# A change to a kernel

A Trainium2 kernel in raw Bass. Each change is traced through the code before it is run; then its result is given, and at the end why.

## The inputs

From the reference program:

~~~python
D_MODEL = 1024
BATCH = 1
SEQ = 1024
DEPTH = 1
DEC_BATCH = 8
DEC_SEQ = 4
PAST_LEN = 1024
PAGE_SIZE = 128
MIX_WIDTH = D_MODEL
GLA_WIDTH = MIX_WIDTH // 2
GLA_HEADS = 4
GLA_DV = GLA_WIDTH // GLA_HEADS
GLA_DK = GLA_DV // 2
GLA_KEY = GLA_HEADS * GLA_DK
GLA_GATE_RANK = 16
GLA_GATE_TAU = 16.0
GLA_CHUNK = 64
DSA_WIDTH = MIX_WIDTH - GLA_WIDTH
DSA_HEADS = 8
DSA_HEAD_DIM = DSA_WIDTH // DSA_HEADS
DSA_KV_HEADS = 2
DSA_KV_WIDTH = DSA_KV_HEADS * DSA_HEAD_DIM
IDX_HEADS = 4
IDX_DIM = 64
TOPK_MAX = 256
Q_BLOCK = 128
N_GROUPS = 4
EXPERTS_PER_GROUP = 4
N_EXPERTS = N_GROUPS * EXPERTS_PER_GROUP
TOP_K_IN_GROUP = 2
D_EXPERT = 256
EPS = 1e-6
IN_SIZES = (GLA_KEY, GLA_KEY, GLA_WIDTH, GLA_GATE_RANK, GLA_WIDTH,
            DSA_WIDTH, DSA_KV_WIDTH, DSA_KV_WIDTH, IDX_HEADS * IDX_DIM, IDX_DIM, IDX_HEADS)
IN_TOTAL = sum(IN_SIZES)
kernel_name = "hymba_gla_dsa_hmoe_adaln_step"
_gather_rows = jax.vmap(lambda a, i: a[i])
~~~

The reference program's inputs, by name, type and shape:

~~~text
x_prompt: float32 [1, 1024, 1024]
x_sample: float32 [8, 4, 1024]
cache_k: float32 [1, 80, 128, 2, 64]
cache_v: float32 [1, 80, 128, 2, 64]
cache_idx_k: float32 [1, 80, 128, 64]
state_gla: float32 [1, 8, 4, 64, 128]
page_table: int32 [8, 8]
c_prompt: float32 [1, 1024]
c_sample: float32 [8, 1024]
w_ada: float32 [1, 1024, 6144]
b_ada: float32 [1, 6144]
norm1_g: float32 [1, 1024]
w_in: float32 [1, 1024, 2644]
w_gla_gate2: float32 [1, 16, 256]
b_gla_gate: float32 [1, 256]
gla_norm_g: float32 [1, 128]
w_out: float32 [1, 1024, 1024]
norm2_g: float32 [1, 1024]
w_route_group: float32 [1, 1024, 4]
b_route_group: float32 [1, 4]
w_route_expert: float32 [1, 1024, 16]
b_route_expert: float32 [1, 16]
w_exp_gate: float32 [1, 16, 1024, 256]
w_exp_up: float32 [1, 16, 1024, 256]
w_exp_down: float32 [1, 16, 256, 1024]
final_norm_g: float32 [1024]
~~~

## The kernel

This version passes the check below. Parts that the changes do not touch are left out, as marked.

~~~python
from contextlib import ExitStack
import numpy as np
import concourse.bass as bass
from concourse import mybir
F32 = mybir.dt.float32
F16 = mybir.dt.float16
BF16 = mybir.dt.bfloat16
U16 = mybir.dt.uint16
I32 = mybir.dt.int32
ALU = mybir.AluOpType
ACT = mybir.ActivationFunctionType
AX = mybir.AxisListType
P = 128
D = 1024
KT = D // P
SEQ = 1024
NSEQ = 8
DT = 4
NS = NSEQ * DT
NT = SEQ // P
TILES = NT + 1
TOK = SEQ + NS
PAGES = 8
PAST = PAGES * P
LS = PAST + NS
# ... lines 26 to 31 left out
HD = 64
GQ = 4
TOPK = 256
# ... lines 35 to 37 left out
BLOCKS = (2 * TOK - NE) // BLK + NE
# ... lines 39 to 43 left out
BIG = 1e30
# ... lines 45 to 49 left out
HIGH_BITS, LOW_BITS = 15, 16
# ... lines 51 to 56 left out
def constants():
    s, t = np.arange(P)[:, None], np.arange(P)[None, :]
    n = np.arange(NS)
    same = n[:, None] // DT == n[None, :] // DT
    block_start = BLK * np.array([STREAM * (2 * (j % 2) + half) + j // 2 for half in range(2) for j in range(STEPS)])
    parts = {
        "ident": (s == t),
        "s_le_t": (s <= t),
        "future": BIG * (t > s),
        "s_lt_t": (s < t),
        "ones": np.ones((P, P)),
        "samp_rows": np.concatenate([(s == DT * (4 * half + t // 32) + t % DT) for half in range(2)], axis=1),
        "sel4": (s % NS == np.arange(NS)[None, :]),
        "samp_s_le_t": np.pad(same & (n[:, None] <= n[None, :]), ((0, P - NS), (0, 0))),
        "samp_hidden": np.pad(BIG * ~(same & (n[None, :] <= n[:, None])), ((0, P - NS), (0, 0))),
        "seq_row": np.pad(n[:, None] // DT == np.arange(NSEQ)[None, :], ((0, P - NS), (0, 0))),
        "inter_rows": np.concatenate([(s % 32 < 2 * DT) & (s % 32 // DT == half) & (n[None, :] == DT * (4 * of_set + s // 32) + s % DT)
# ... lines 74 to 76 left out
        "token_no": (P * np.arange(TILES)[None, :] + s) * (P * np.arange(TILES)[None, :] + s < TOK),
# ... lines 78 to 107 left out
INDEX_JOBS = [(i, s0, min(512, P * (i + 1) - s0)) for i in range(TOPK // P, NT) for s0 in range(0, P * (i + 1), 512)]
class Own:
    def __init__(self, engine, sem):
        self.engine, self.sem, self.n = engine, sem, 0
    def did(self, instruction):
        instruction.then_inc(self.sem, 1)
        self.n += 1
        return self.n
    def wait(self, n=None):
        self.engine.wait_ge(self.sem, self.n if n is None else n)
def hybrid_decoder_step(nc, place, a, a_out):
    jobs, first_gla, first_gr, first_dq = projections()
    n_jobs = len(jobs)
    job_of = {j: n for n, j in enumerate(jobs)}
    first_gqk = job_of["gqk_part", 0, 0]
    n_gqk = job_of["gv", 0, 0] - first_gqk
    m_dram = nc.dram_tensor("adaln_rows", (1 + NSEQ, 6 * D), F32, kind="Internal").ap()
    h2_dram = nc.dram_tensor("h2_rows", (TOK, D), F32, kind="Internal").ap()
    y_of_slot = nc.dram_tensor("y_of_slot", (SLOTS, D), F32, kind="Internal").ap()
    with ExitStack() as ctx:
        def sb(name, shape, dt=F32):
            return ctx.enter_context(nc.sbuf_tensor(name, shape, dt))
        def sem(name):
            return ctx.enter_context(nc.semaphore(name))
# ... lines 132 to 135 left out
        def K(name, r=P):
            at, w = place[name]
            return const[0:r, at:at + w]
# ... lines 139 to 151 left out
        marks = sb("marks", [P, 2, LS], U16)
        REP, HT, W, KS, G = 0, 7168, 15616, 23808, 38208
# ... lines 154 to 168 left out
        h_t = at(HT, KT, TOK)
# ... lines 170 to 173 left out
        dk_t = at(KS + 2304, TOK)
        ik_t = at(KS + 3360, TOK)
        iq_t = at(KS + 4416, 2, TOK)
        ik_rows = at(KS + 6528, TILES, HD)
        glr_t = at(KS + 7104, TOK)
# ... lines 179 to 183 left out
        score = [at(mask_at[i], P * (i + 1)) for i in range(NT)] + [at(mask_at[NT], LS)]
# ... lines 185 to 198 left out
        gq_t = at(G, 2, TOK)
        gk_t = at(G + 2112, 2, TOK)
        b_t = at(G + 4224, 2, TOK)
        gv = at(G + 6336, TILES, GW)
        tmp_t = at(REP + 4096, 2, TOK)
        reset16 = mem[:, REP + 6208:REP + 6208 + TOK // 2].bitcast(F16)
        attn_g = at(REP, 2, H_GLA, P)
        k_rows = at(REP + 1024, 2, 2, P)
# ... lines 207 to 260 left out
        s_top = sem("s_topk_steps")
# ... lines 262 to 264 left out
        q_own = at(REP + 4096, NSEQ, 2, 32)
        inter_rows = at(KS + 7104, 2, 2 * DV)
        k_own = at(REP + 4608, NSEQ, 2 * P, r=NS)
        state_in = at(G + 4224, NSEQ, 2, DV)
        dq_t = at(G, GQ, TOK)
        mix_t = at(HT, KT, TOK)
# ... lines 271 to 304 left out
        def at16(offset, *shape):
            n = int(np.prod(shape))
            v = at(offset, (n + 1) // 2).bitcast(F16)[:, 0:n]
# ... lines 308 to 357 left out
        top_t = sb("top_t", [P, 7], I32)
        top_try = sb("top_try", [P, 7], I32)
        top_keep = sb("top_keep", [P, 7], I32)
        top_keep_f = sb("top_keep_f", [P, 7])
        top_low = sb("top_low", [P, 7])
        top_try_low = sb("top_try_low", [P, 7])
        top_count = sb("top_count", [P, 7])
        top_want = sb("top_want", [P, 7])
        top_sign = sb("top_sign", [P, 7])
        top_cut = sb("top_cut", [P, 7])
# ... lines 368 to 375 left out
        s_mix_g_t = sem("s_mix_g_t")
# ... lines 377 to 383 left out
        s_experts_known = sem("s_experts_known")
        s_h2_turned = sem("s_h2_turned")
        s_h2 = sem("s_h2")
        s_gate_up = sem("s_gate_up")
        s_down = sem("s_down")
        s_y_ready = sem("s_y_ready")
# ... lines 390 to 395 stand in the diff
        s_state = sem("s_state")
        s_states_out = sem("s_states_out")
        s_state_samp = sem("s_state_samp")
        s_mix_g = sem("s_mix_g")
        s_rep2_loaded = sem("s_rep2_loaded")
# ... lines 401 to 415 left out
        s_masks = sem("s_masks")
# ... lines 417 to 469 left out
        turns = [(k, slot, b) for k, (pair, n) in enumerate(groups) for slot in range(2) for b in range(pair[slot] + 1)]
# ... lines 471 to 480 left out
        TOP_STEPS = HIGH_BITS * (TILES - 2 + 5) + 1 + LOW_BITS * (TILES - 2 + 4)
# ... lines 482 to 489 left out
        def load_pages(engine, b, found, name, to, loaded):
            cache = a[name][0]
            for p, page in enumerate(found[b]):
# ... lines 493 to 496 left out
        def _(sp):
# ... lines 498 to 503 left out
            def load_ada(n_pass, ring, between=lambda k: None):
                at_c = slice(n_pass * ADA_W, (n_pass + 1) * ADA_W)
                for k in range(KT + 1):
                    between(k)
                    n = n_pass * (KT + 1) + k
# ... lines 509 to 553 left out
            sp.wait_ge(s_top, TOP_STEPS)
# ... lines 555 to 568 left out
            sp.wait_ge(s_mix_g_t, TILES)
# ... lines 570 to 580 left out
            def load_gate_up(j, half, e, needed):
                for n, name in enumerate(("w_exp_gate", "w_exp_up")):
# ... lines 583 to 622 left out
        def _(pool):
            own = Own(pool, s_own_pool)
            def rep_rows(dst, chunk, loaded):
                c = slice(chunk * D, (chunk + 1) * D)
                pool.dma_start(dst[:, 0, :], m_dram[0:1, c].to_broadcast([P, D])).then_inc(loaded, 16)
                for t in range(DT):
                    pool.dma_start(dst[t:NS:DT, 1, :], m_dram[1:1 + NSEQ, c]).then_inc(loaded, 16)
# ... lines 630 to 638 left out
            for half in range(2):
                of_rows = lambda x: x.rearrange("p (q h t) -> p q h t", q=4, t=DT)[:, :, 0:GQ, :]
                own.did(pool.tensor_tensor(of_rows(iw_spread[:, half, :]), of_rows(K("samp_rows", NS)[:, half * P:(half + 1) * P]),
                                           iw[0:NS, NT, :].unsqueeze(1).unsqueeze(3).to_broadcast([NS, 4, GQ, DT]), ALU.mult))
# ... lines 643 to 655 left out
            own.did(pool.memset(reset16[:, 0:SEQ:P], 0.0))
            own.did(pool.memset(reset16[:, SEQ:TOK:DT], 0.0))
            own.did(pool.memset(score[1][:, 0:P], 0.0))
            own.did(pool.tensor_copy(score[0], K("future")))
            own.did(pool.tensor_copy(score[1][:, P:2 * P], K("future")))
# ... lines 661 to 665 left out
                    pool.dma_start(m_dram[:, n * ADA_W + c * ADA_C:n * ADA_W + (c + 1) * ADA_C],
                                   ada_m1[QUAD * c:QUAD * c + 1 + NSEQ, :]).then_inc(s_ada_stored[n - 1], 16)
            pool.memset(state[:, :, :], 0.0).then_inc(s_pool_prepared, 1)
            pool.wait_ge(s_gate_dve, GQ_READY)
            own.did(pool.memset(q_own[:, :, :, :], 0.0))
            own.wait()
# ... lines 672 to 683 stand in the diff
                pool.dma_start(a_out["gla_state_prompt"][0, 0, 2 * j:2 * j + 2].rearrange("a k v -> (a k) v"), state[:, j, :]).then_inc(s_states_out, 16)
            pool.wait_ge(s_state_samp, 1)
            for j in range(2):
                pool.dma_start(a_out["gla_state_sample"][0, :, 2 * j:2 * j + 2].rearrange("b a k v -> (a k) b v"), state_in[:, :, j, :]).then_inc(s_states_out, 16)
            pool.wait_ge(s_proj, job_of["gr", NT, 0] + 1)
            load_pages(nc.gpsimd, RING - 1, found, "cache_k", near_pages, s_kp)
            pool.wait_ge(s_top, TOP_STEPS)
# ... lines 691 to 696 left out
            for n in range(2):
                for g in range(GQ):
                    head = (n * GQ + g) * DT
                    last = pool.tensor_copy(dq_samp[n * HD:(n + 1) * HD, :, head:head + DT],
                                            dq_t[n * HD:(n + 1) * HD, g, SEQ:TOK].rearrange("p (b t) -> p b t", t=DT))
            last.then_inc(s_dq_samp, 1)
# ... lines 703 to 714 left out
            pool.tensor_copy(lt16, K("s_lt_t"))
            pool.tensor_copy(ones16, K("ones"))
            pool.tensor_copy(place16, K("place_no"))
            pool.tensor_copy(block16, K("block_start"))
            pool.tensor_copy(token16, K("token_no")).then_inc(s_pool_prepared, 1)
# ... lines 720 to 744 left out
            for i in range(TILES):
                r = rows(i)
                for n, y in enumerate((y_a, y_b)):
# ... lines 748 to 752 left out
        def _(pe):
            ident = K("ident")
# ... lines 755 to 762 left out
            def ada_products(ring, n_pass, k):
                n = n_pass * (KT + 1) + k
                slot = n % len(ring)
                pe.wait_ge(s_ada[slot], 16 * (n // len(ring) + 1))
                for c in range(4):
                    w = ring[slot][0:P if k < KT else 1, c * ADA_C:(c + 1) * ADA_C]
                    x = c_t[:, k, :] if k < KT else K("ones", 1)[:, 0:QUAD]
                    mm = pe.matmul(psum[QUAD * c:QUAD * (c + 1), ADA_BANK[n_pass], :], x, w, start=(k == 0), stop=(k == KT))
# ... lines 771 to 787 left out
            def project(n):
# ... lines 789 to 801 left out
                if kind in ("gv", "gr") and i == NT:
                    pe.wait_ge(s_evac, job_of[f"{kind}_part", 0, 0] + 1)
                    mm = pe.matmul(bank[0:NS, :], K("sel4"), samp_part, start=True, stop=True)
                elif kind in ("gqk", "dq") and c == 2:
                    pe.wait_ge(s_evac, job_of[f"{kind}_part", 0, 0] + 1)
                    mm = pe.matmul(bank[:, 0:NS], samp_part[:, i * P:(i + 1) * P], K("sel4"), start=True, stop=True)
                elif kind.endswith("_part"):
# ... lines 809 to 813 left out
                    for k in range(KT):
                        g = slice(QUAD * (k % 4), QUAD * (k % 4) + QUAD)
                        mm = pe.matmul(bank[g, :], h_t[:, k, SEQ:TOK], w[:, k, :], start=(k < 4), stop=(k >= 4))
                elif kind in ("tm_dsa", "gv", "gr"):
                    parts = {"tm_dsa": [(w_dsa, 0, 256, 0), (w_dsa, C_IK - C_DKV, HD + GQ, 256)],
                             "gv": [(w_slot[1], 0, 512, 0)], "gr": [(w_slot[0], 0, 512, 0)]}[kind]
                    for w, c0, width, to in parts:
                        for k in range(KT):
                            mm = pe.matmul(bank[0:rows(i), to:to + width], h_t[:, k, cols(i)], w[:, k, c0:c0 + width],
                                           start=(k == 0), stop=(k == KT - 1))
                elif kind == "iq_samp":
                    for k in range(KT):
                        mm = pe.matmul(bank[0:NS, 0:GQ * HD], h_t[:, k, SEQ:TOK], w_dsa[:, k, C_IQ - C_DKV:C_IK - C_DKV],
# ... lines 827 to 866 left out
            def index_job(job):
                i, s0, width = INDEX_JOBS[job]
                for h in range(GQ):
# ... lines 870 to 873 left out
                    pe.matmul(psum[:, 4 + h, 0:width], iq_t[half, h // 2, cols(i)], ik_t[half, s0:s0 + width],
# ... lines 875 to 883 left out
            def own_logits():
                pe.wait_ge(s_ixs_relu, IQ_TURNED)
                for of_set in range(2):
                    mm = pe.matmul(psum[:, 3, (2 + of_set) * NS:(3 + of_set) * NS],
                                   iq_own[0:HD, SET * of_set:SET * (of_set + 1), :].rearrange("p b r -> p (b r)"), ik_t[0:HD, SEQ:TOK],
# ... lines 889 to 924 left out
            for c, (t0, n_t) in enumerate(TOKEN_CHUNKS):
                for of_set in range(2):
                    mm = pe.matmul(psum[0:NS, (4, 5, 7)[c], 0:n_t], iw_set[:, of_set, :], relu_samp[:, of_set, t0:t0 + n_t],
                                   start=(of_set == 0), stop=(of_set == 1))
            mm.then_inc(s_ixs_sum, 1)
            slices = [(n_pass, k) for n_pass in (1, 2) for k in range(KT + 1)]
            for n in range(first_gla, first_gqk):
# ... lines 932 to 938 stand in the diff
            pe.wait_ge(s_ada_m, 3)
            pe.wait_ge(s_score, NT - 2 + 1)
            half_of = lambda h: slice(DK * (h % 2), DK * (h % 2) + DK)
            pe.wait_ge(s_gate_dve, GK_READY)
            pe.wait_ge(s_gate_dve, GQ_READY)
            for c in range(TILES):
# ... lines 945 to 947 left out
                for h in HEADS_BY_HALF:
                    if h == 1:
                        own.wait()
                    mm = pe.matmul(psum[0:r, 2 + c % 2, h * r:(h + 1) * r], gk_t[half_of(h), h // 2, at_c], gq_t[half_of(h), h // 2, at_c],
# ... lines 952 to 955 left out
                if c >= 1:
                    pe.wait_ge(s_gla_k_kept, c)
# ... lines 958 to 961 left out
                if ("dq", c - GQ, 0) in job_of and c - GQ >= 0:
                    project(job_of["dq", c - GQ, 0])
                if c == NT - 1:
                    project(job_of["gr_part", 0, 0])
                pe.wait_ge(s_attn_masked, c + 1)
# ... lines 967 to 973 stand in the diff
                            for b in range(4 * of_set, 4 * of_set + 4):
                                mm = pe.matmul(psum[32 * (b % 4):32 * (b % 4) + 32, 3, (of_set * 2 + j) * DV:(of_set * 2 + j + 1) * DV],
                                               q_own[:, b, j, :], state_in[:, b, j, :], start=True, stop=True)
                    mm.then_inc(s_inter, 1)
                if c >= 2:
                    pe.wait_ge(s_o_kept, c - 1)
                if c < NT:
                    for h in HEADS_BY_HALF:
# ... lines 982 to 985 left out
                        mm = pe.matmul(o, gq_t[half_of(h), h // 2, at_c], state_mid[half_of(h), h // 2, :], start=False, stop=True)
                        if h == 2:
                            own.did(mm)
                else:
                    pe.wait_ge(s_inter_kept, 1)
                    o = psum[0:r, 5 + c % 2, :]
                    for half in range(2):
                        for of_set in range(2):
                            of_rows = K("inter_rows")[:, (of_set * 2 + half) * NS:(of_set * 2 + half + 1) * NS]
# ... lines 995 to 1000 left out
                if c < NT:
                    pe.wait_ge(s_gla_k_kept, c + 1)
                    if c >= 1:
                        pe.wait_ge(s_state, c)
                    for h in range(H_GLA):
                        mm = pe.matmul(psum[half_of(h), 7, (h // 2) * DV:(h // 2 + 1) * DV], k_rows[:, c % 2, h // 2, half_of(h)],
                                       gv[:, c, h * DV:(h + 1) * DV], start=True, stop=True)
                    mm.then_inc(s_kv, 1)
# ... lines 1009 to 1014 stand in the diff
                        for h in range(H_GLA):
                            o = (b % 2) * 2 * DV + (h // 2) * DV
                            mm = pe.matmul(psum[half_of(h), bank, o:o + DV], k_own[:, b, (h // 2) * P + (h % 2) * DK:(h // 2) * P + (h % 2) * DK + DK],
                                           gv[0:NS, NT, h * DV:(h + 1) * DV], start=True, stop=True)
                    mm.then_inc(s_kv, 1)
# ... lines 1020 to 1054 left out
            def turn_mix_g(i):
                r = rows(i)
                pe.wait_ge(s_mix_g, i + 1)
                if i >= 2:
                    pe.wait_ge(s_mix_g_t, i - 1)
                for k in range(4):
# ... lines 1061 to 1070 stand in the diff
                    pe.matmul(psum[:, 4 + 2 * half + c, :], visible, score[NT][0:NS, c * 512:(c + 1) * 512], start=False, stop=True)
# ... lines 1072 to 1077 stand in the diff
                    t = pe.transpose(psum[:, 4 + 2 * half + p // 4, (p % 4) * P:(p % 4 + 1) * P], p_samp[:, half, p * P:(p + 1) * P], ident)
                t = pe.transpose(psum[0:NS, 2 + half, 0:P], p_samp[:, half, PAST:LS], ident)
                t.then_inc(s_p_samp_turned, 1)
            def score_pair(u):
                i, g, _, _ = unit_of(u)
                _, slot, second, _ = units[u]
# ... lines 1084 to 1130 left out
            def out_products():
                pe.wait_ge(s_row_min, len(units))
                pe.wait_ge(s_w_out_loaded, 48)
                for c in range(2):
                    for k in range(KT):
                        g = slice(QUAD * (k % 4), QUAD * (k % 4) + QUAD)
                        mm = pe.matmul(psum[g, 2 + c, :], mix_t[:, k, SEQ:TOK], w_out[:, k, c * 512:(c + 1) * 512], start=(k < 4), stop=(k >= 4))
                mm.then_inc(s_out_part, 1)
            for m, (k, slot, b) in enumerate(turns):
# ... lines 1140 to 1153 left out
            def out_project(i):
# ... lines 1155 to 1159 left out
                for c in range(2):
                    if i == NT:
                        mm = pe.matmul(psum[0:r, 2 * (i % 2) + c, :], K("sel4"), out_part[:, c, :], start=True, stop=True)
# ... lines 1163 to 1267 left out
        def _(act):
# ... lines 1269 to 1277 left out
            def keep_ada(n_pass, m):
                act.wait_ge(s_ada_used, (n_pass + 1) * (KT + 1))
                if n_pass == 2:
                    act.wait_ge(s_ada_stored[0], 64)
                act.activation(m, psum[:, (2, 2, 3)[n_pass], :], copy).then_inc(s_ada_m, 1)
            act.wait_ge(s_const, 48)
            act.wait_ge(s_ss, 2)
            for g in range(TILES // 3):
# ... lines 1286 to 1291 left out
                own.did(act.activation(rstd[:, at_g], ss[:, at_g], ACT.Ln, scale=1.0 / D, bias=K("eps")))
# ... lines 1293 to 1297 left out
            for k in range(MOD_DVE, KT):
                last = act.activation(h_t[:, k, 0:SEQ], h_t[:, k, 0:SEQ], ACT.Identity, scale=gain1_t[:, k, 0:1], bias=shift1_t[:, k, 0:1])
            last.then_inc(s_h_t, 1)
            def keep(n):
# ... lines 1302 to 1317 left out
                elif kind == "gqk":
                    if i < 2:
                        k = act.activation(gq_t[:, i, t0:t0 + n_t], bank[:, 0:n_t], copy, scale=DK ** -0.5)
# ... lines 1321 to 1349 left out
            def relu_job(job):
                i, s0, width = INDEX_JOBS[job]
                for h in range(GQ):
# ... lines 1353 to 1356 left out
                    act.activation(relu_out[:, h, 0:width], psum[:, 4 + h, 0:width], ACT.Relu, scale=HD ** -0.5).then_inc(s_relu, 1)
            def keep_queries():
                act.wait_ge(s_ixs, IQ_TURNED)
                act.activation(iw_set, psum[:, 3, 0:2 * NS].rearrange("p (s t) -> p s t", s=2), copy)
                for h in range(GQ):
                    kept = act.activation(iq_own[:, :, h * DT:(h + 1) * DT], psum[:, 2, h * NS:(h + 1) * NS].rearrange("p (b t) -> p b t", b=NSEQ), copy)
# ... lines 1363 to 1392 left out
            act.activation(tmp_t, tmp_t, ACT.Ln, bias=K("one")).then_inc(s_gate_act, 1)
# ... lines 1394 to 1396 left out
            sums = tmp_t[:, :, 0:SEQ].rearrange("p j (c t) -> p j c t", t=P)
            act.activation(e_mid, sums[:, :, :, P // 2 - 1], ACT.Exp, scale=1 / TAU)
            act.activation(e_last, sums[:, :, :, P - 1], ACT.Exp, scale=1 / TAU)
            act.activation(e_seq, tmp_t[:, :, SEQ + DT - 1:TOK:DT], ACT.Exp, scale=1 / TAU)
# ... lines 1401 to 1415 left out
            def rstd_gla(i):
                r = rows(i)
                own.wait(squared[i])
                act.activation(rstd_g[0:r, i, :], ss_g[0:r, i, :], ACT.Sqrt, scale=1.0 / DV, bias=K("eps", r)).then_inc(s_rstd_g, 1)
            for c in range(TILES):
# ... lines 1421 to 1424 left out
                act.activation(k_rows[0:r, c % 2, :, :], psum[0:r, 4, 0:2 * P].rearrange("p (j k) -> p j k", j=2), copy).then_inc(s_gla_k_kept, 1)
# ... lines 1426 to 1436 left out
                    own.wait(squared[-1])
                for h in range(H_GLA):
                    n = own.did(act.activation(squares[0:r, h * DV:(h + 1) * DV], psum[0:r, 5 + c % 2, h * DV:(h + 1) * DV], ACT.Square, accum_out=ss_g[0:r, c, h:h + 1]))
                squared.append(n)
                act.activation(gv[0:r, c, :], psum[0:r, 5 + c % 2, :], copy).then_inc(s_o_kept, 1)
# ... lines 1442 to 1448 stand in the diff
            for b in range(NSEQ):
                act.wait_ge(s_k_pages_turned, b + 1)
                if b >= SET:
                    act.wait_ge(s_k_seq_used, 1)
                turned = psum[:, 0:2, :] if b % 2 else psum[:, 2:4, :]
                act.activation(k_seq_t[:, b % SET, :].rearrange("p (c n) -> p c n", c=2), turned, copy).then_inc(s_k_seq_t, 1)
            def keep_mix_g(i):
                r = rows(i)
                act.wait_ge(s_mix_g_turned, i + 1)
# ... lines 1458 to 1471 stand in the diff
                act.wait_ge(s_p_samp_turned, half + 1)
                act.activation(p_samp_t[:, half, 0:PAGES, :].rearrange("p (c k) r -> p c (k r)", c=2), psum[:, 4 + 2 * half:6 + 2 * half, :], copy)
                act.activation(p_samp_t[0:NS, half, PAGES, :], psum[0:NS, 2 + half, 0:P], copy).then_inc(s_p_samp_t, 1)
            act.wait_ge(s_p_inv, 1)
            for half in range(2):
                act.wait_ge(s_o_samp, half + 1)
                act.activation(o_samp[:, half, :], psum[:, 4 + 2 * half, 0:P], copy, scale=p_sum[:, 2 * half:2 * half + 1]).then_inc(s_o_samp_rows, 1)
            for half in range(2):
                act.wait_ge(s_v_pages_used, half + 1)
                for n in range(2):
                    of_head = psum[n * HD:(n + 1) * HD, 5 + 2 * half, 0:P].rearrange("p (b n g t) -> p n g b t", b=SET, n=2, g=GQ)[:, n]
                    at_tokens = slice(SEQ + half * SET * DT, SEQ + (half + 1) * SET * DT)
                    for g in range(GQ):
                        kept = act.activation(mix_t[n * HD:(n + 1) * HD, 4 + g, at_tokens].rearrange("p (b t) -> p b t", t=DT), of_head[:, g], copy)
# ... lines 1486 to 1503 left out
            o_after = {GROUP_BLOCKS * k + (pair[0] if slot == 0 else GROUP_BLOCKS - 1) + KEPT_AFTER: (k, slot)
                       for k, (pair, n) in enumerate(groups) for slot in range(2)}
            for u in range(PER_GROUP):
                exponent(u)
            for m, (k, slot, b) in enumerate(turns):
# ... lines 1509 to 1520 left out
            def square2(i):
# ... lines 1522 to 1525 left out
                act.activation(rstd[0:r, i:i + 1], ss[0:r, i:i + 1], ACT.Sqrt, scale=1.0 / D, bias=K("eps", r)).then_inc(s_rstd2, 1)
# ... lines 1527 to 1570 left out
            for i in range(TILES):
# ... lines 1572 to 1575 left out
                act.activation(y_rstd[0:r, i:i + 1], y_ss[0:r, i:i + 1], ACT.Sqrt, scale=1.0 / D, bias=K("eps", r)).then_inc(s_y_rstd, 1)
        @block.vector
        def _(dve):
# ... lines 1579 to 1606 left out
            for k in range(MOD_DVE):
                last = own.did(dve.tensor_scalar(h_t[:, k, 0:SEQ], h_t[:, k, 0:SEQ], gain1_t[:, k, 0:1], shift1_t[:, k, 0:1], ALU.mult, ALU.add))
            samp = h_t[:, :, SEQ:TOK].rearrange("p k (s t) -> p k s t", t=DT)
            of_seq = lambda m: m[:, :, 1:].unsqueeze(3).to_broadcast([P, KT, NSEQ, DT])
# ... lines 1611 to 1614 left out
            for job, (i, s0, width) in enumerate(INDEX_JOBS):
                to = score[i][:, s0:s0 + width]
                for h in range(GQ):
# ... lines 1618 to 1620 left out
                    x, w = relu_out[:, h, 0:width], iw[:, i, h:h + 1]
# ... lines 1622 to 1627 left out
                if s0 + width == P * (i + 1):
                    dve.wait_ge(s_ix_sum, n)
                    dve.tensor_tensor(score[i][:, i * P:], score[i][:, i * P:], K("future"), ALU.subtract).then_inc(s_score, 1)
            rowsets = [(i, P, P * (i + 1)) for i in range(2, NT)] + [(NT, NS, LS)]
            n_sets = len(rowsets)
            def count_above(cuts, compare, sets=range(n_sets)):
                start = own.n
                for step, j in enumerate(sets):
                    i, r, width = rowsets[j]
                    if step >= 2:
                        own.wait(start + step - 1)
                    own.did(dve.tensor_scalar(marks[0:r, j % 2, 0:width].bitcast(F16), score[i][0:r, 0:width], cuts[j], None,
                                              compare, ALU.add, accum_out=top_count[0:r, j:j + 1]))
            def choose_sign(sets):
                some = slice(sets[0], sets[-1] + 1)
                own.wait()
                count_above([0.0] * n_sets, ALU.is_ge, sets)
                own.wait()
                own.did(dve.tensor_scalar(top_sign[:, some], top_count[:, some], float(TOPK), None, ALU.is_ge))
                own.wait()
                for j in sets:
                    width = rowsets[j][2]
                    own.did(dve.tensor_scalar(top_want[:, j:j + 1], top_sign[:, j:j + 1], float(TOPK - (width - TOPK + 1)),
                                              float(width - TOPK + 1), ALU.mult, ALU.add))
                own.wait()
                own.did(dve.tensor_scalar(top_sign[:, some], top_sign[:, some], 2.0, -1.0, ALU.mult, ALU.add))
                own.wait()
                for j in sets:
                    i, r, width = rowsets[j]
                    own.did(dve.tensor_scalar(score[i][0:r, 0:width], score[i][0:r, 0:width], top_sign[0:r, j:j + 1], None, ALU.mult))
            own.did(dve.memset(top_count[:, :], 0.0))
            own.did(dve.memset(top_t[:, :], 0))
            dve.wait_ge(s_score, NT - 2)
            choose_sign(range(n_sets - 1))
            dve.wait_ge(s_ixs_sum, 1)
            own.did(dve.tensor_copy(score[NT][0:NS, 0:512], psum[0:NS, 4, :]))
            own.did(dve.tensor_copy(score[NT][0:NS, 512:PAST], psum[0:NS, 5, :]))
            dve.tensor_tensor(score[NT][0:NS, PAST:LS], psum[0:NS, 7, 0:NS], K("samp_hidden", NS), ALU.subtract).then_inc(s_score, 1)
            dve.wait_ge(s_score, NT - 2 + 1)
            choose_sign(range(n_sets - 1, n_sets))
            own.wait()
            high = [halves[0:r, width_before[i]:width_before[i] + width].bitcast(BF16) for i, r, width in rowsets]
            low = [halves[0:r, width_before[i]:width_before[i] + width] for i, r, width in rowsets]
            for j, (i, r, width) in enumerate(rowsets):
                own.did(dve.tensor_copy(high[j], score[i][0:r, 0:width].bitcast(BF16)[:, 1:2 * width:2]))
            own.wait()
            def count_halves(base, values, cuts):
                for j, (i, r, width) in enumerate(rowsets):
                    if j >= 2:
                        dve.wait_ge(s_top, base + j - 1)
                    dve.tensor_scalar(marks[0:r, j % 2, 0:width].bitcast(values[j].dtype), values[j], cuts[0:r, j:j + 1], None,
                                      ALU.is_ge, ALU.add, accum_out=top_count[0:r, j:j + 1]).then_inc(s_top, 1)
            steps = n_sets + 5
            dve.tensor_copy(top_try[:, :], top_t[:, :]).then_inc(s_top, 1)
            def seek_high(first, last):
                with dve.Fori(first, last) as bit:
                    dve.wait_ge(s_top, bit * steps + 1)
                    dve.tensor_tensor(top_try[:, :], top_t[:, :], bits[:, bass.ds(bit, 1)].to_broadcast([P, n_sets]), ALU.bitwise_or).then_inc(s_top, 1)
                    dve.wait_ge(s_top, bit * steps + 2)
                    count_halves(bit * steps + 2, high, top_try[:, :].bitcast(F32))
                    dve.wait_ge(s_top, bit * steps + 2 + n_sets)
                    dve.tensor_tensor(top_keep_f[:, :], top_count[:, :], top_want[:, :], ALU.is_ge).then_inc(s_top, 1)
                    dve.wait_ge(s_top, bit * steps + 3 + n_sets)
                    dve.tensor_scalar(top_keep[:, :], top_keep_f[:, :], -1.0, None, ALU.mult).then_inc(s_top, 1)
                    dve.wait_ge(s_top, bit * steps + 4 + n_sets)
                    dve.tensor_tensor(top_try[:, :], top_try[:, :], top_keep[:, :], ALU.bitwise_and).then_inc(s_top, 1)
                    dve.wait_ge(s_top, bit * steps + 5 + n_sets)
                    dve.tensor_tensor(top_t[:, :], top_t[:, :], top_try[:, :], ALU.bitwise_or).then_inc(s_top, 1)
            def centre_gates():
# ... lines 1697 to 1704 left out
                sums = tmp_t[:, :, 0:SEQ].rearrange("p j (c t) -> p j c t", t=P)
                mid, end = sums[:, :, :, P // 2 - 1], sums[:, :, :, P - 1]
                dve.tensor_tensor(e_rest, end, mid, ALU.subtract).then_inc(s_gate_dve, 1)
                for j in range(2):
                    n = own.did(dve.tensor_tensor(b_t[:, j, 0:SEQ].rearrange("p (c t) -> p c t", t=P), sums[:, j],
                                                  mid[:, j].unsqueeze(2).to_broadcast([P, NT, P]), ALU.subtract))
                n = own.did(dve.tensor_copy(b_t[:, :, SEQ:TOK], tmp_t[:, :, SEQ:TOK]))
# ... lines 1712 to 1718 left out
            dve.wait_ge(s_top, HIGH_BITS * steps + 1)
            for j, (i, r, width) in enumerate(rowsets):
                cut = top_t[0:r, j:j + 1].bitcast(F32)
                own_low = score[i][0:r, 0:width].bitcast(U16)[:, 0:2 * width:2]
                mark = marks[0:r, j % 2, 0:width]
# ... lines 1724 to 1727 left out
                own.did(dve.scalar_tensor_tensor(mark, high[j], cut, own_low, ALU.is_equal, ALU.mult))
                own.wait()
                own.did(dve.tensor_scalar(low[j], high[j], cut, 65535.0, ALU.is_gt, ALU.mult))
                own.wait()
                joined.append(own.did(dve.tensor_tensor(low[j], low[j], mark, ALU.add)))
            own.did(dve.memset(top_low[:, :], 0.0))
            own.wait()
            base = HIGH_BITS * steps + 1
            low_steps = n_sets + 4
            assert TOP_STEPS == LOW_BITS * low_steps + base
            def seek_low(first, last):
                with dve.Fori(first, last) as bit:
                    low_bit = K("low_bits")[:, bass.ds(bit, 1)].to_broadcast([P, n_sets])
                    at_0 = bit * low_steps + base
                    dve.wait_ge(s_top, at_0)
                    dve.tensor_tensor(top_try_low[:, :], top_low[:, :], low_bit, ALU.add).then_inc(s_top, 1)
                    dve.wait_ge(s_top, at_0 + 1)
                    count_halves(at_0 + 1, low, top_try_low[:, :])
                    dve.wait_ge(s_top, at_0 + 1 + n_sets)
                    dve.tensor_tensor(top_keep_f[:, :], top_count[:, :], top_want[:, :], ALU.is_ge).then_inc(s_top, 1)
                    dve.wait_ge(s_top, at_0 + 2 + n_sets)
                    dve.tensor_tensor(top_keep_f[:, :], top_keep_f[:, :], low_bit, ALU.mult).then_inc(s_top, 1)
                    dve.wait_ge(s_top, at_0 + 3 + n_sets)
                    dve.tensor_tensor(top_low[:, :], top_low[:, :], top_keep_f[:, :], ALU.add).then_inc(s_top, 1)
            dve.wait_ge(s_evac, first_gqk + n_gqk)
            dve.wait_ge(s_gate_act, EXP_Q)
            dve.tensor_tensor(gq_t, gq_t, tmp_t, ALU.mult).then_inc(s_gate_dve, 1)
# ... lines 1755 to 1757 left out
            def mix_gla(i):
                r = rows(i)
                o = gv[0:r, i, :].rearrange("p (h v) -> p h v", h=H_GLA)
                dve.wait_ge(s_rstd_g, i + 1)
                own.wait(own.did(dve.reciprocal(rstd_g[0:r, i, :], rstd_g[0:r, i, :])))
                dve.wait_ge(s_evac, job_of["gr", i, 0] + 1)
                for h in range(H_GLA):
# ... lines 1765 to 1770 stand in the diff
                dve.wait_ge(s_attn, c + 1)
                if c >= 2:
                    dve.wait_ge(s_o, c - 1)
                if c < NT:
                    dve.tensor_tensor(attn_g[:, c % 2, :, :], psum[:, 2 + c % 2, :].rearrange("p (h t) -> p h t", h=H_GLA),
                                      K("s_le_t").unsqueeze(1).to_broadcast([P, H_GLA, P]), ALU.mult).then_inc(s_attn_masked, 1)
                    if c >= 1:
                        dve.wait_ge(s_o, c)
                        dve.wait_ge(s_state, c)
                    dve.tensor_tensor(state_mid, state, spread(e_mid[:, :, c], DV), ALU.mult).then_inc(s_state_mid, 1)
                else:
# ... lines 1782 to 1787 stand in the diff
                if c < NT:
                    n = own.did(dve.tensor_tensor(state_new, psum[:, 7, 0:2 * DV].rearrange("p (j v) -> p j v", j=2), spread(e_rest[:, :, c], DV), ALU.mult))
                    n = own.did(dve.tensor_tensor(state, state, spread(e_last[:, :, c], DV), ALU.mult))
                    own.wait(n)
                    dve.tensor_tensor(state, state, state_new, ALU.add).then_inc(s_state, 1)
                    if c >= 1:
                        mix_gla(c - 1)
                else:
                    mix_gla(c - 1)
                    dve.wait_ge(s_o, TILES)
                    for q, bank in enumerate((2, 3, 4, 7)):
                        s2 = state_in[:, 2 * q:2 * q + 2, :, :].rearrange("p b j v -> p (b j v)")
                        n = own.did(dve.tensor_tensor(s2, s2, psum[:, bank, :], ALU.add))
                    own.wait(n)
                    for j in range(2):
# ... lines 1803 to 1838 stand in the diff
                own.did(dve.tensor_reduce(p_min[:, 2 + n:3 + n], psum[:, n, 0:NS], AX.X, ALU.min))
                own.wait()
                dve.tensor_tensor(p_min[:, n:n + 1], p_min[:, n:n + 1], p_min[:, 2 + n:3 + n], ALU.min).then_inc(s_samp_min, 1)
            dve.wait_ge(s_p_samp_exp, 2)
            own.did(dve.tensor_tensor(p_sum[:, 0:4:2], p_sum[:, 0:4:2], p_sum[:, 1:4:2], ALU.add))
            own.wait()
            dve.reciprocal(p_sum[:, 0:4:2], p_sum[:, 0:4:2]).then_inc(s_p_inv, 1)
            dve.wait_ge(s_mix_g_t, TILES)
            def mask_and_min(u):
                i, g, n, x = unit_of(u)
                k = units[u][0]
                width = P * (i + 1)
# ... lines 1851 to 1854 left out
                if i >= 2:
                    dve.wait_ge(s_masks, i - 1)
                banks = psum[:, score_bank(u):score_bank(u) + (width + 511) // 512, :].rearrange("p c s -> p (c s)")[:, 0:width]
                dve.tensor_tensor_reduce(x, banks, score[i], 1.0, 3 * BIG, ALU.add, ALU.min,
# ... lines 1859 to 1873 left out
            for g, r in ((0, P), (1, NS)):
                last = own.did(dve.scalar_tensor_tensor(gain2[0:r, g, :], gain2[0:r, g, :], 1.0, norm2[0:r, :], ALU.add, ALU.mult))
            own.wait(last)
# ... lines 1877 to 1916 left out
            def first_largest(x, to, at_col):
                step(dve.tensor_reduce(col9[:, at_col, :], x, AX.X, ALU.max))
                step(dve.tensor_tensor(to, x, over(col9[:, at_col, :], TILES, EG), ALU.is_equal))
                step(dve.tensor_tensor_scan(count_run.rearrange("p i e -> p (i e)"), K("run_on"), to.rearrange("p i e -> p (i e)"), 0.0, ALU.mult, ALU.add))
                step(dve.scalar_tensor_tensor(to, count_run, 1.0, to, ALU.is_equal, ALU.mult))
# ... lines 1922 to 1930 left out
            step(dve.scalar_tensor_tensor(le, e_hot[:, 0], -BIG, le, ALU.mult, ALU.add))
# ... lines 1932 to 1941 left out
            step(dve.tensor_scalar(blocks_i, psum[:, 1, 0:NE], float(BLK - 1), None, ALU.add))
            step(dve.tensor_tensor(blocks_i, blocks_i, bits[:, HIGH_BITS + 1:HIGH_BITS + 2].to_broadcast([P, NE]), ALU.bitwise_and))
            step(dve.tensor_copy(blocks_of, blocks_i))
            step(dve.tensor_tensor_scan(blocks_end, K("ones")[:, 0:NE], blocks_of, 0.0, ALU.mult, ALU.add))
            own.did(dve.tensor_tensor(blocks_of, blocks_end, blocks_of, ALU.subtract))
            dve.tensor_scalar(ended[0:BLOCKS, :], blocks_end[0:BLOCKS, :], K("block_col", BLOCKS)[:, 0:1], None,
                              ALU.is_le, ALU.add, accum_out=expert_col[0:BLOCKS, :]).then_inc(s_routed, 1)
# ... lines 1949 to 1957 left out
            own.did(dve.tensor_tensor(slot_low, place16.unsqueeze(1).to_broadcast([P, 2 * TILES, BLK]), over(pair_low, 2 * TILES, BLK), ALU.is_equal))
            own.wait()
            step(dve.tensor_tensor(slot_block, block16.unsqueeze(1).to_broadcast([P, 2 * TILES, BLOCKS]),
                                   over(pair_block, 2 * TILES, BLOCKS), ALU.is_equal))
            for n in range(2):
                half_of = slice(n * TILES, (n + 1) * TILES)
                last = own.did(dve.tensor_tensor(slot_token[:, half_of], slot_block[:, half_of], over(token16, TILES, BLOCKS), ALU.mult))
# ... lines 1965 to 1968 left out
            step(dve.tensor_scalar(blocks[0:1, :], psum[0:1, 3, 0:BLOCKS], float(NE - 1), None, ALU.min))
# ... lines 1970 to 1978 left out
            own.did(dve.tensor_tensor(slot_low32, K("place_no").unsqueeze(1).to_broadcast([P, 2 * TILES, BLK]), over(pair_low, 2 * TILES, BLK), ALU.is_equal))
# ... lines 1980 to 1982 left out
            step(dve.tensor_scalar(row_of_slot, pair_block, float(BLK * STREAM), None, ALU.is_ge))
            for n in (2, 3):
                step(dve.scalar_tensor_tensor(row_of_slot, pair_block, float(n * BLK * STREAM), row_of_slot, ALU.is_ge, ALU.add))
            step(dve.scalar_tensor_tensor(row_of_slot, row_of_slot, float(BLK - 4 * BLK * STREAM), pair_low, ALU.mult, ALU.add))
# ... lines 1987 to 2033 left out
OUTPUTS = {
    "y_prompt": (1, SEQ, D), "y_sample": (NSEQ, DT, D),
    "k_prompt": (1, 1, NT, P, 2, HD), "v_prompt": (1, 1, NT, P, 2, HD), "idx_k_prompt": (1, 1, NT, P, HD),
    "gla_state_prompt": (1, 1, H_GLA, DK, DV),
    "k_sample": (1, NSEQ, DT, 2, HD), "v_sample": (1, NSEQ, DT, 2, HD), "idx_k_sample": (1, NSEQ, DT, HD),
# ... lines 2039 to 2052 left out
~~~

## The check

Each version is built for the chip and then run in the instruction-level simulator with its race detector on. The run must end, and the outputs must be finite and agree with the reference within bounds. A version can fail by a data race, a semaphore race, a deadlock, NaN or inf, wrong values, a read of memory that it has not written, or a refusal by the build. The simulator fills memory that was never written with NaN and refuses most reads of bytes that still belong to an earlier tile.

## Change 1, to the kernel above

~~~diff
--- before.py
+++ after.py
@@ -390,6 +390,7 @@
         s_pool_prepared = sem("s_pool_prepared")
         s_gla_k_kept = sem("s_gla_k_kept")
         s_own_rows = sem("s_own_rows")
+        Q_OWN, K_OWN = 1, 2
         s_inter = sem("s_inter")
         s_inter_kept = sem("s_inter_kept")
         s_o_kept = sem("s_o_kept")
@@ -672,12 +673,8 @@
             for half in range(2):
                 at_half = slice(half * DK, half * DK + DK)
                 for j in range(2):
-                    pool.tensor_copy(q_own[at_half, :, j, half * DT:(half + 1) * DT],
-                                     gq_t[at_half, j, SEQ:TOK].rearrange("p (b t) -> p b t", t=DT))
-            pool.wait_ge(s_gla_k_kept, TILES)
-            for b in range(NSEQ):
-                last = pool.tensor_scalar(k_own[:, b, :], k_rows[0:NS, NT % 2, :, :].rearrange("p j c -> p (j c)"),
-                                          K("seq_row", NS)[:, b:b + 1], None, ALU.mult)
+                    last = pool.tensor_copy(q_own[at_half, :, j, half * DT:(half + 1) * DT],
+                                            gq_t[at_half, j, SEQ:TOK].rearrange("p (b t) -> p b t", t=DT))
             last.then_inc(s_own_rows, 1)
             pool.wait_ge(s_state, NT)
             for j in range(2):
@@ -932,7 +929,7 @@
                 project(n)
             for j in range(n_gqk):
                 project(first_gqk + j)
-                for n_pass, k in slices[j * len(slices) // n_gqk:(j + 1) * len(slices) // n_gqk]:
+                for n_pass, k in slices[j * len(slices) // (n_gqk - 3):(j + 1) * len(slices) // (n_gqk - 3)]:
                     ada_products(ada_ring1, n_pass, k)
             for n in range(first_gqk + n_gqk, first_gr):
                 project(n)
@@ -967,7 +964,7 @@
                 if c < NT:
                     pe.wait_ge(s_state_mid, c + 1)
                 else:
-                    pe.wait_ge(s_own_rows, 1)
+                    pe.wait_ge(s_own_rows, Q_OWN)
                     pe.wait_ge(s_st_in, 32)
                     for of_set in range(2):
                         for j in range(2):
@@ -1009,6 +1006,7 @@
                 else:
                     pe.wait_ge(s_attn_masked, TILES)
                     pe.wait_ge(s_gla_k_kept, TILES)
+                    pe.wait_ge(s_own_rows, K_OWN)
                     pe.wait_ge(s_state, NT)
                     for b in range(NSEQ):
                         bank = (2, 3, 4, 7)[b // 2]
@@ -1061,10 +1059,7 @@
                     t = pe.transpose(psum[:, 2 + i % 2, k * r:(k + 1) * r], gv[0:r, i, k * P:(k + 1) * P], ident[0:r, 0:r])
                 t.then_inc(s_mix_g_turned, 1)
             pe.wait_ge(s_k_seq_t, NSEQ)
-            for i in range(TILES):
-                turn_mix_g(i)
             pe.wait_ge(s_masks, NT - 1)
-            pe.wait_ge(s_mix_g_t, TILES)
             for half in range(2):
                 visible = K("samp_rows", NS)[:, half * P:(half + 1) * P]
                 for c in range(2):
@@ -1072,6 +1067,9 @@
                 pe.matmul(psum[:, half, 0:NS], dq_samp[:, SET * half:SET * (half + 1), :].rearrange("p b r -> p (b r)"), dk_t[:, SEQ:TOK],
                           start=True, stop=False)
                 pe.matmul(psum[:, half, 0:NS], visible, score[NT][0:NS, PAST:LS], start=False, stop=True).then_inc(s_samp_scores, 1)
+            for i in range(TILES):
+                turn_mix_g(i)
+            pe.wait_ge(s_mix_g_t, TILES)
             for half in range(2):
                 pe.wait_ge(s_p_samp_exp, half + 1)
                 for p in range(PAGES):
@@ -1442,7 +1440,7 @@
                 if c >= 1:
                     rstd_gla(c - 1)
             rstd_gla(TILES - 1)
-            act.wait_ge(s_own_rows, 1)
+            act.wait_ge(s_own_rows, Q_OWN)
             for n in range(first_dq, n_jobs):
                 keep(n)
             act.wait_ge(s_proj, n_jobs)
@@ -1458,14 +1456,16 @@
                 act.activation(mix_t[:, 0:4, cols(i)], psum[:, 2 + i % 2, 0:4 * r].rearrange("p (k t) -> p k t", k=4), copy,
                                scale=gla_g[:, 0:1]).then_inc(s_mix_g_t, 1)
             act.wait_ge(s_w_small, 128)
-            for i in range(TILES):
-                keep_mix_g(i)
             for half in range(2):
+                for i in range(3 * half, 3 * half + 3):
+                    keep_mix_g(i)
                 act.wait_ge(s_samp_min, half + 1)
                 act.activation(p_samp[:, half, 0:PAST].rearrange("p (c s) -> p c s", c=2), psum[:, 4 + 2 * half:6 + 2 * half, :], ACT.Exp,
                                scale=-1.0, bias=p_min[:, half:half + 1], accum_out=p_sum[:, 2 * half:2 * half + 1])
                 act.activation(p_samp[:, half, PAST:LS], psum[:, half, 0:NS], ACT.Exp,
                                scale=-1.0, bias=p_min[:, half:half + 1], accum_out=p_sum[:, 2 * half + 1:2 * half + 2]).then_inc(s_p_samp_exp, 1)
+            for i in range(6, TILES):
+                keep_mix_g(i)
             act.wait_ge(s_states_out, 64)
             act.wait_ge(s_mix_g, TILES)
             for half in range(2):
@@ -1765,6 +1765,39 @@
                     last = dve.scalar_tensor_tensor(o[:, h, :], o[:, h, :], rstd_g[0:r, i, h:h + 1], silu_gr[0:r, i % 2, h * DV:(h + 1) * DV],
                                                     ALU.mult, ALU.mult)
                 last.then_inc(s_mix_g, 1)
+            def find_cuts():
+                dve.wait_ge(s_top, TOP_STEPS)
+                own.did(dve.tensor_copy(top_try[:, :], top_low[:, :]))
+                own.wait()
+                own.did(dve.tensor_tensor(top_t[:, :], top_t[:, :], top_try[:, :], ALU.bitwise_or))
+                own.wait()
+                own.did(dve.tensor_scalar(top_keep_f[:, :], top_t[:, :].bitcast(F32), 2.0 ** -126, None, ALU.is_ge))
+                own.wait()
+                own.did(dve.tensor_tensor(top_cut[:, :], top_t[:, :].bitcast(F32), top_keep_f[:, :], ALU.mult))
+                own.wait()
+                own.did(dve.tensor_tensor(top_cut[:, :], top_cut[:, :], top_sign[:, :], ALU.mult))
+                for j, (i, r, width) in enumerate(rowsets):
+                    own.did(dve.tensor_scalar(score[i][0:r, 0:width], score[i][0:r, 0:width], top_sign[0:r, j:j + 1], None, ALU.mult))
+                own.wait()
+                count_above([top_cut[0:r, j:j + 1] for j, (i, r, width) in enumerate(rowsets)], ALU.is_gt)
+                own.wait()
+                own.did(dve.tensor_scalar(top_want[:, :], top_count[:, :], -1.0, float(TOPK), ALU.mult, ALU.add))
+            def make_mask(j):
+                i, r, width = rowsets[j]
+                x, cut = score[i][0:r, 0:width], top_cut[0:r, j:j + 1]
+                mark, run = marks[0:r, 0, 0:width].bitcast(F16), marks[0:r, 1, 0:width].bitcast(F16)
+                if j >= 1:
+                    dve.wait_ge(s_masks, j)
+                own.did(dve.tensor_scalar(mark, x, cut, None, ALU.is_equal))
+                own.wait()
+                own.did(dve.tensor_tensor_scan(run, mark, mark, 0.0, ALU.add, ALU.max))
+                own.wait()
+                own.did(dve.scalar_tensor_tensor(mark, run, top_want[0:r, j:j + 1], mark, ALU.is_le, ALU.mult))
+                own.wait()
+                own.did(dve.scalar_tensor_tensor(mark, x, cut, mark, ALU.is_gt, ALU.add))
+                own.wait()
+                dve.tensor_scalar(x, mark, -BIG, BIG, ALU.mult, ALU.add).then_inc(s_masks, 1)
+            MASKS_FIRST = 3
             spread = lambda e, w: e.unsqueeze(2).to_broadcast([P, 2, w])
             for c in range(TILES):
                 r = rows(c)
@@ -1782,6 +1815,14 @@
                     dve.tensor_tensor(attn_samp.rearrange("p (h t) -> p h t", h=H_GLA),
                                       psum[0:NS, 2 + c % 2, 0:H_GLA * NS].rearrange("p (h t) -> p h t", h=H_GLA),
                                       K("samp_s_le_t", NS).unsqueeze(1).to_broadcast([NS, H_GLA, NS]), ALU.mult).then_inc(s_attn_masked, 1)
+                    dve.wait_ge(s_gla_k_kept, TILES)
+                    for b in range(NSEQ):
+                        last = dve.tensor_scalar(k_own[:, b, :], k_rows[0:NS, NT % 2, :, :].rearrange("p j c -> p (j c)"),
+                                                 K("seq_row", NS)[:, b:b + 1], None, ALU.mult)
+                    last.then_inc(s_own_rows, 1)
+                    find_cuts()
+                    for j in range(MASKS_FIRST):
+                        make_mask(j)
                 if c < NT:
                     seek_low(c * LOW_BITS // NT, (c + 1) * LOW_BITS // NT)
                 dve.wait_ge(s_kv, c + 1)
@@ -1803,36 +1844,8 @@
                         s2 = dve.tensor_tensor(state_in[:, :, j, :], state_in[:, :, j, :], e_seq[:, j, :].unsqueeze(2).to_broadcast([P, NSEQ, DV]), ALU.mult)
                     s2.then_inc(s_state_samp, 1)
             mix_gla(TILES - 1)
-            dve.wait_ge(s_top, TOP_STEPS)
-            own.did(dve.tensor_copy(top_try[:, :], top_low[:, :]))
-            own.wait()
-            own.did(dve.tensor_tensor(top_t[:, :], top_t[:, :], top_try[:, :], ALU.bitwise_or))
-            own.wait()
-            own.did(dve.tensor_scalar(top_keep_f[:, :], top_t[:, :].bitcast(F32), 2.0 ** -126, None, ALU.is_ge))
-            own.wait()
-            own.did(dve.tensor_tensor(top_cut[:, :], top_t[:, :].bitcast(F32), top_keep_f[:, :], ALU.mult))
-            own.wait()
-            own.did(dve.tensor_tensor(top_cut[:, :], top_cut[:, :], top_sign[:, :], ALU.mult))
-            for j, (i, r, width) in enumerate(rowsets):
-                own.did(dve.tensor_scalar(score[i][0:r, 0:width], score[i][0:r, 0:width], top_sign[0:r, j:j + 1], None, ALU.mult))
-            own.wait()
-            count_above([top_cut[0:r, j:j + 1] for j, (i, r, width) in enumerate(rowsets)], ALU.is_gt)
-            own.wait()
-            own.did(dve.tensor_scalar(top_want[:, :], top_count[:, :], -1.0, float(TOPK), ALU.mult, ALU.add))
-            for j, (i, r, width) in enumerate(rowsets):
-                x, cut = score[i][0:r, 0:width], top_cut[0:r, j:j + 1]
-                mark, run = marks[0:r, 0, 0:width].bitcast(F16), marks[0:r, 1, 0:width].bitcast(F16)
-                if j >= 1:
-                    dve.wait_ge(s_masks, j)
-                own.did(dve.tensor_scalar(mark, x, cut, None, ALU.is_equal))
-                own.wait()
-                own.did(dve.tensor_tensor_scan(run, mark, mark, 0.0, ALU.add, ALU.max))
-                own.wait()
-                own.did(dve.scalar_tensor_tensor(mark, run, top_want[0:r, j:j + 1], mark, ALU.is_le, ALU.mult))
-                own.wait()
-                own.did(dve.scalar_tensor_tensor(mark, x, cut, mark, ALU.is_gt, ALU.add))
-                own.wait()
-                dve.tensor_scalar(x, mark, -BIG, BIG, ALU.mult, ALU.add).then_inc(s_masks, 1)
+            for j in range(MASKS_FIRST, n_sets):
+                make_mask(j)
             for n in range(2):
                 dve.wait_ge(s_samp_scores, n + 1)
                 own.did(dve.tensor_reduce(p_min[:, n:n + 1], psum[:, 4 + 2 * n:6 + 2 * n, :], AX.XY, ALU.min))
~~~

### Trace

1. The hunks, in order.
 - Names: `Q_OWN, K_OWN = 1, 2` for `s_own_rows`.
 - Pool: the `k_own` block and its wait `pool.wait_ge(s_gla_k_kept, TILES)` go. The `q_own` copies now carry `last.then_inc(s_own_rows, 1)`.
 - PE projection: the `slices` divisor changes from `n_gqk` to `n_gqk - 3`.
 - PE at c == NT: waits `Q_OWN` before the `q_own` matmuls and `K_OWN` before the `k_own` matmuls.
 - PE tail: `turn_mix_g` (banks 2, 3) moves behind the sample score matmuls (banks 0, 1, 4 to 7).
 - ACT: waits `Q_OWN` before `keep(first_dq..)`. `keep_mix_g` is split 3, 3, 3 around the two sample exponents.
 - DVE: `find_cuts` and `make_mask` become functions. At c == NT, DVE writes `k_own`, increments `s_own_rows`, and makes three masks. The other four follow `mix_gla(TILES - 1)`.

2. The slices. `slices` holds 2 × 9 = 18 pairs. With m = `n_gqk - 3`, trip j = 0 starts at 0, and each trip's end is the next trip's start. Trip j = m - 1 ends at 18m // m = 18. The last three trips slice from 18 upward and are empty. Every pair is used once and in the same order, and each product still waits on its own ring slot in `pe.wait_ge(s_ada[slot], ...)`. The products only come earlier beside the projections. The parts of the ring loader that would show its pacing are left out; the printed lines give no fault here.

3. `k_own` memory. `k_own` starts at REP + 4608 and is 8 × 256 = 2048 words long, ending at 6656. `q_own` is 8 × 2 × 32 = 512 words, from 4096 to 4608, so the two do not touch. `k_own` does cover part of `tmp_t` (4096 to 6208) and of `reset16` (from 6208). Does the DVE write overtake a reader? DVE's own last printed read of `tmp_t` is `dve.tensor_tensor(gq_t, gq_t, tmp_t, ALU.mult)`, issued before the loop over c. The Trainium skill's PSUM page says that VectorE's queue is strict FIFO. By the DVE page's DRAIN rule an op normally starts after the previous one empties, and many waited operations lie between. ACT's last `tmp_t` work is behind `dve.wait_ge(s_gate_act, EXP_Q)`. The overlap closes on the printed lines.

4. Source of `k_own`. `k_rows[0:NS, NT % 2]` is slot 0, written by ACT for c = 8, with `s_gla_k_kept` reaching 9. DVE now waits `s_gla_k_kept, TILES`, so the removed pool wait has its counterpart. Operands are in SBUF, start at partition 0 and are legal for VectorE. PE's reader waits `s_own_rows, K_OWN`; a value of 2 needs both increments, so this read is covered.

5. Now the value 1. The two increments of `s_own_rows` are Pool's, after the last `q_own` copy, and DVE's, after the last `k_own` multiply. PE does `pe.wait_ge(s_own_rows, Q_OWN)` and then reads `q_own` with `state_in`. Can DVE's increment be the one that makes the count 1? That depends on whether DVE is ordered after Pool's copies.
 DVE at c = 8 waits `s_attn` 9, `s_o` 7, then `s_gla_k_kept` 9. `s_attn` comes from the PE scores of gk and gq, issued before PE's `Q_OWN` wait. `s_gla_k_kept` comes from ACT's copy of bank 4, in the ACT loop before `act.wait_ge(s_own_rows, Q_OWN)`. Neither reads `q_own` nor waits for it.
 Pool's earlier `memset(state)` increments `s_pool_prepared`, but the `q_own` memset and copies come after that instruction. Ordering with it therefore says nothing about the copies. The branch's other lines, including `attn_samp`, hold no wait on Pool.

6. Could an earlier trip supply the order? For c < 8, DVE waits `s_state`, `s_o`, `s_kv` and `s_attn`, produced by PE or by DVE itself. PE's first wait on `s_own_rows` is in the c == NT branch. Pool's next increment after `q_own` is for the state stores, on `s_states_out`, and ACT waits for that only much later. No printed chain goes from Pool's `q_own` copies to DVE's increment.
 So on a legal schedule Pool is late, DVE raises the count to 1, and PE passes `Q_OWN` with `q_own` half written. ACT's `Q_OWN` wait asks for the same count. It guards `dq_t = at(G, GQ, TOK)`, which lies over `gq_t`, the source of Pool's copies.

7. Does elapsed time excuse this? Pool's copies can begin once GQ_READY arrives, long before c = 8, so in the likely run Pool's increment is first and the numbers would be right. Yet the wait at 1 can be satisfied by either of two unordered increments, and DVE's increment is also unordered with PE's wait at 1. That is a property of the program's ordering, not of one run's timing.

8. Early masks. `seek_low` is called for c = 0 to 7 and covers bits 0 to 16, so `s_top` reaches TOP_STEPS through DVE's own work before `find_cuts`. `make_mask(j)` waits `s_masks, j`; the counts run 1 to 3, then 4 to 7. PE waits `s_masks, NT - 1` = 7, matching the seven row sets. `marks` is no longer used by the low search. `top_t`, `top_low` and `top_sign` are not rewritten in between. This closes.

9. Does c == NT lock up? DVE reaches `dve.wait_ge(s_kv, 9)` after masks that depend only on itself. PE needs `s_attn_masked` 9, `s_state` 8 (c = 7 done) and `s_own_rows` 2, all of which come before DVE's wait. No cycle.

10. The tail order. PE issues the sample scores, which need `s_masks` and no `s_mix_g_t`. ACT keeps mixes 0 to 2, then waits `s_samp_min` 1, which DVE gives after `s_samp_scores` alone. PE's `turn_mix_g(4)` waits `s_mix_g_t` 3, which is already available; `turn_mix_g(5)` waits 4, which ACT gives after the first exponent. Mixes 6 to 8 follow the second exponent. PE waits `s_mix_g_t` 9 before the `p_samp` transposes in banks 2 and 3. Banks 0, 1 and 4 to 7 stay disjoint from the mix banks. No cycle and no bank meeting appears. Where `p_samp` lies relative to `gv` is left out.

11. Weighing. The slices, masks, `k_own` bytes and tail order close. PE's `Q_OWN` wait does not: one semaphore is raised by Pool and by DVE with no order between them, and the wait at 1 takes either. A data race on `q_own` is the consequence on a late-Pool schedule, while the ambiguous wait exists on every schedule. The forecast is a semaphore race on `s_own_rows`.

Verdict before the run: it fails with a semaphore race (chance of passing: 8 in 100).

### Result

The version failed with a semaphore race.

~~~text
SemaphoreRace: PE (I-5846) waits for semaphore $168 s_own_rows >= 1, which can be met by Pool (I-4256) (incremented it to 1) and also by DVE (I-10781) (incremented it to 2): on hardware the wait may pass after either.
~~~

## Trying a fix

Steps 5 and 6 found this fault: PE's wait at 1 on `s_own_rows` (I-5846) can be met by Pool's increment (I-4256) or DVE's (I-10781). A repair can order DVE's increment after Pool's with one DVE wait on `Q_OWN`.

~~~diff
--- before.py
+++ after.py
@@ -1817,4 +1817,5 @@
                                       K("samp_s_le_t", NS).unsqueeze(1).to_broadcast([NS, H_GLA, NS]), ALU.mult).then_inc(s_attn_masked, 1)
                     dve.wait_ge(s_gla_k_kept, TILES)
+                    dve.wait_ge(s_own_rows, Q_OWN)
                     for b in range(NSEQ):
                         last = dve.tensor_scalar(k_own[:, b, :], k_rows[0:NS, NT % 2, :, :].rearrange("p j c -> p (j c)"),
~~~

DVE can raise the count to 2 only after Pool has raised it to 1, so both waits at `Q_OWN` count Pool's increment alone. Pool needs only earlier gate work, so no cycle forms, and no semaphore or byte is added. The remaining risk is a hidden race in the new tail order, such as `p_samp` against `gv`, whose placement is left out. A pass is more likely than not. Chance of passing: 77 in 100.

The patched version passed the check.

The run confirms the one added wait and, with it, the early masks and the tail order that the forecast called a risk over left-out lines; the patched version was not run on a chip. "Pool needs only earlier gate work" is false: Pool first issues its `m_dram` stores, in a partly left-out loop. The patch cures the fault but over-orders: the `k_own` multiplies and early masks now wait for Pool. A separate semaphore for `k_own` would avoid that.

## Why change 1 failed

A count cannot say who raised it. For a wait for at least a count, an increment that it does not count is safe when ordered after the wait or after the increments that it does count. Before the change Pool alone raised `s_own_rows`. The Trainium skill's overview says that engines run in parallel and synchronize only through semaphores, so on a chip a late Pool would leave `q_own` unfinished when PE reads it.

The trace in hindsight. The forecast before the change was run was right, and by the true cause. Step 5 decided it, and step 6 carried it through the earlier trips. Step 7's guess about the likely order of the two increments agrees with the message.

Step 8 is false in "`seek_low` is called for c = 0 to 7 and covers bits 0 to 16": with `LOW_BITS` 16 and `NT` 8 it is two bits a trip, bits 0 to 15. The conclusion about `TOP_STEPS` stands. Step 6's list of DVE's waits for c < 8 is incomplete, and not all of them come from PE or DVE: `mix_gla(c - 1)` also waits on `s_evac` and on `s_rstd_g`, which ACT raises. No printed line ties either to Pool's copies, so its conclusion stands.

The patched version keeps the slices, the early masks, `k_own` on DVE and the tail order, so the simulator accepts them together. Steps 2, 3 and 10 rested partly on left-out lines: step 3 says that the overlap closes on the printed lines, but the reads of `reset16` are not printed.

To carry over. When work moves to another engine but keeps incrementing a shared semaphore, check for every wait below the total that each increment it does not count is ordered after the wait or after the increments that it does count.
